# A change to a kernel

A Trainium2 kernel in Tile. Each change is traced through the code before it is run; then its result is given, and at the end why.

## The inputs

From the reference program:

~~~python
D_MODEL = 1024
BATCH = 1
SEQ = 512
DEPTH = 2
CTX_LEN = 256
GRID_W = 64
HEAD_DIM = 64
NA_HEADS = 6
NA_KR = 8
NA_KW = 16
NA_QB = 16
NA_SPAN = NA_QB + NA_KW
SWA_HEADS = 6
SWA_KV_HEADS = 2
SWA_WINDOW = 128
SWA_BLOCK = 128
FNET_GROUPS = 4
FNET_GROUP_DIM = 64
NA_WIDTH = NA_HEADS * HEAD_DIM
SWA_WIDTH = SWA_HEADS * HEAD_DIM
SWA_KV_WIDTH = SWA_KV_HEADS * HEAD_DIM
FNET_WIDTH = FNET_GROUPS * FNET_GROUP_DIM
D_MIX = NA_WIDTH + SWA_WIDTH + FNET_WIDTH
D_IN = 3 * NA_WIDTH + SWA_WIDTH + 2 * SWA_KV_WIDTH + FNET_WIDTH
IN_SPLITS = (NA_WIDTH, 2 * NA_WIDTH, 3 * NA_WIDTH, 3 * NA_WIDTH + SWA_WIDTH,
             3 * NA_WIDTH + SWA_WIDTH + SWA_KV_WIDTH, 3 * NA_WIDTH + SWA_WIDTH + 2 * SWA_KV_WIDTH)
D_FF = 256 * ((8 * D_MODEL // 3 + 255) // 256)
N_SUB = 3
N_MOD = 3 * N_SUB
MACARON_WEIGHT = 0.5
ROPE_BASE = 10000.0
RMS_EPS = 1e-6
NEG_INF = -1e30
kernel_name = 'hybrid_natten_swa_fnet_macaron_dit'
_drawn_inputs = setup_inputs
def setup_inputs(seed: int = 0) -> dict:
    key = jax.random.key(seed)
    ks = jax.random.split(key, 14)
    nrm = jax.random.normal
    f32 = jnp.float32
    return {
        'x': nrm(ks[0], (BATCH, SEQ, D_MODEL), f32),
        'c': nrm(ks[1], (BATCH, D_MODEL), f32),
        'ctx': nrm(ks[2], (BATCH, CTX_LEN, D_MODEL), f32),
        'c_ctx': nrm(ks[3], (D_MODEL,), f32),
        'w_mod': nrm(ks[4], (DEPTH, D_MODEL, N_MOD * D_MODEL), f32) * (0.5 * D_MODEL ** -0.5),
        'b_mod': nrm(ks[5], (DEPTH, N_MOD * D_MODEL), f32) * 0.01,
        'g_pre': 1.0 + 0.01 * nrm(ks[6], (DEPTH, N_SUB, D_MODEL), f32),
        'g_post': 1.0 + 0.01 * nrm(ks[7], (DEPTH, N_SUB, D_MODEL), f32),
        'w_ffn_in': nrm(ks[8], (DEPTH, 2, D_MODEL, 2 * D_FF), f32) * D_MODEL ** -0.5,
        'w_ffn_out': nrm(ks[9], (DEPTH, 2, D_FF, D_MODEL), f32) * D_FF ** -0.5,
        'w_in': nrm(ks[10], (DEPTH, D_MODEL, D_IN), f32) * D_MODEL ** -0.5,
        'w_out': nrm(ks[11], (DEPTH, D_MIX, D_MODEL), f32) * D_MIX ** -0.5,
        'na_rpb': nrm(ks[12], (DEPTH, NA_HEADS, 2 * NA_KR - 1, 2 * NA_KW - 1), f32) * 0.1,
        'swa_sink': nrm(ks[13], (DEPTH, SWA_HEADS), f32) * 0.5,
    }
def setup_inputs(seed=0):
    import zlib
    import numpy as np
    out = dict(_drawn_inputs(seed))
    spreads = {}
    factors = {'b_mod': 2.891, 'g_pre': 8.0, 'g_post': 8.0, 'na_rpb': 8.0, 'swa_sink': 8.0}
    for name, (base, spread) in spreads.items():
        noise = np.random.default_rng([zlib.crc32(name.encode()), seed]).standard_normal(out[name].shape)
        drawn = base * np.exp(spread * noise) if base else spread * noise
        out[name] = __import__('jax').numpy.asarray(drawn.astype(out[name].dtype))
    for name, factor in factors.items():
        out[name] = (out[name] * factor).astype(out[name].dtype)
    return out
~~~

## The kernel

This version passes the check below. Parts that the changes do not touch are left out, as marked.

~~~python
import heapq
from contextlib import ExitStack
import numpy as np
import concourse.bass as bass
import concourse.tile as tile
from concourse import mybir
from concourse.masks import make_identity
F32 = mybir.dt.float32
F32R = mybir.dt.float32r
BF16 = mybir.dt.bfloat16
AF = mybir.ActivationFunctionType
ALU = mybir.AluOpType
PSUM = bass.MemoryType.PSUM
D = 1024
KT = 8
NL = 512
NC = 256
NT = NL + NC
DEPTH = 2
DFF = 2816
NPAIR = DFF // 128
CHUNKS = [3, 3, 3, 3, 3, 3, 4]
# ... lines 23 to 25 left out
NEG = -1e30
NA_ST = [0, 64, 192, 256]
NA_SLOT = [(2, 3), (6, 7), (7, 8), (4, 5)]
# ... lines 29 to 38 left out
WIN_ORDER = ["av0", "aq0", "ak0", "av1", "aq1", "ak1", "av2", "aq2", "ak2", "bv", "bk", "bq0", "bq1", "bq2", "fu0", "fu1"]
class Event:
    def __init__(self):
        self.time, self.val, self.waiters = None, None, []
# ... lines 43 to 48 left out
class Sched:
    LAT = 0.15
    def __init__(self):
        self.busy = {}
# ... lines 53 to 56 left out
    def spawn(self, gen, prio=5):
        th = Thread(gen, prio, self.cur.t if self.cur else 0.0)
        self.alive += 1
        self._advance(th)
    def set(self, ev, val=None):
        ev.time, ev.val = (self.cur.t if self.cur else 0.0), val
        ws, ev.waiters = ev.waiters, []
        for th in ws:
            th.t = max(th.t, ev.time + self.LAT)
            self._advance(th, val)
    def rel(self, name, n=1):
        r = self.res[name]
        r.n += n
        t = self.cur.t if self.cur else 0.0
        while r.waiters:
            r.waiters.sort(key=lambda e: (e[0].prio, e[2]))
            th, k, _ = r.waiters[0]
            if r.n < k:
                break
            r.waiters.pop(0)
            r.n -= k
            th.t = max(th.t, t)
            self._advance(th)
    def _advance(self, th, val=None):
        prev, self.cur = self.cur, th
        try:
            while True:
                y = th.gen.send(val)
                val = None
                if y[0] == "op":
                    th.op = y
                    self.ready.append(th)
                    return
                if y[0] == "wait":
                    ev = y[1]
                    if ev.time is None:
                        ev.waiters.append(th)
# ... lines 94 to 97 left out
                elif y[0] == "acq":
                    r = self.res[y[1]]
                    k = y[2] if len(y) > 2 else 1
                    if r.n < k or any(e[0].prio <= th.prio for e in r.waiters):
                        self.nseq = getattr(self, "nseq", 0) + 1
                        r.waiters.append((th, k, self.nseq))
# ... lines 104 to 109 left out
    def run(self):
        n = 0
        while self.ready:
            best = None
            for th in self.ready:
                e = th.op[1]
                s = max(self.busy.get(e, 0.0), th.t + (0.0 if th.eng == e else self.LAT))
                key = (s, th.prio, n)
                if best is None or key[:2] < best[0][:2]:
                    best = (key, th)
            (s, _, _), th = best
            self.ready.remove(th)
            _, eng, dur, fn = th.op[:4]
            extra = th.op[4] if len(th.op) > 4 else 0.0
            r = fn()
            if LOG is not None:
                LOG.append((getattr(getattr(r, "ins", r), "name", None), eng, s, dur, th.gen.gi_code.co_name if th.gen.gi_yieldfrom is None else th.gen.gi_code.co_name + ">" + th.gen.gi_yieldfrom.gi_code.co_name))
            self.busy[eng] = s + dur
            th.t, th.eng, th.op = s + dur + extra, eng, None
            self._advance(th)
            n += 1
def op(eng, dur, fn, extra=0.0):
    return ("op", eng, dur, fn, extra)
def wait(ev):
    return ("wait", ev)
def acq(name, n=1):
    return ("acq", name, n)
def t_dve(n, ap=False):
    return n / 960.0 + (0.13 if ap else 0.07)
def t_act(n, ap=False):
    return n / 1200.0 + (0.18 if ap else 0.09)
def t_mm(n):
    return n / 2400.0
class Prog:
    def __init__(self, tc, d):
        self.tc, self.nc, self.d = tc, tc.nc, d
        self.S = Sched()
    def setup(self, es):
        tc, nc, d = self.tc, self.nc, self.d
        pool = lambda name, bufs, **k: es.enter_context(tc.tile_pool(name=name, bufs=bufs, **k))
        self.cp = pool("const", 1)
        self.rawp = pool("raw", RAW_W + RAW_M)
        self.wp = pool("w", W_BUFS)
# ... lines 153 to 159 stand in the diff
                     ("pb", 8), ("bias", 2), ("po", 1), ("u", 0), ("v", 0), ("mq", 0)):
            self.S.res[n] = Res(k)
        cp = self.cp
        self.xp = pool("x", 1)
        self.dp = pool("spill", 1, space=bass.MemoryType.DRAM)
        self.spill = self.dp.tile([128, KT * NT], F32, name="spill")
        self.new_x()
        hh = cp.tile([128, KT * NT], F32R, name="hh")
        hl = cp.tile([128, KT * NT], F32R, name="hl")
        y = cp.tile([128, KT * NT], F32, name="y")
        self.all = [t.rearrange("p (k t) -> p k t", k=KT) for t in (hh, hl)]
        self.hh, self.hl = [{"c": t[:, :, :NC], "l": t[:, :, NC:]} for t in self.all]
        self.y = [y[:, i * D : i * D + D] for i in range(6)]
        self.yb = y.rearrange("p (t k e) -> p t k e", t=6, k=KT)
        n = 2 * NT
        self.u = [t[:, :n].rearrange("p (c t) -> p c t", c=2) for t in (hh, hl)]
        self.ab = [t[:, n : n + 6 * NL].rearrange("p (t c e) -> p t c e", t=6, c=2) for t in (hh, hl)]
# ... lines 177 to 184 stand in the diff
        nc.vector.memset(self.nhalf, -0.5)
        self.junk = cp.tile([128, D], BF16, name="junk")
        self.gsd = self.dp.tile([6 * DEPTH, D], F32, name="gsd")
        cs = cp.tile([128, KT, 2], F32, name="cs")
        nc.sync.dma_start(out=cs, in_=d["ccol"])
        self.cs = cp.tile([128, KT, 2], F32, name="cs_act")
        nc.scalar.activation(self.cs, cs, AF.Silu)
        self.sink = cp.tile([128, 12], F32, name="sink")
        self.bmod = cp.tile([128, DEPTH, NMOD], F32, name="bmod")
        self.gpre = cp.tile([128, DEPTH * 24], F32, name="gpre")
        self.gpost = cp.tile([128, DEPTH * 24], F32, name="gpost")
        self.mod = {(l, s): cp.tile([128, NMOD], F32, name=f"mod{l}{s}") for l in range(DEPTH) for s in "cl"}
        for t, n_ in ((self.bmod, "bmod"), (self.gpre, "gpre"), (self.gpost, "gpost"), (self.sink, "sink")):
# ... lines 198 to 200 left out
        self.mod_ev = {(l, c): Event() for l in range(DEPTH) for c in range(9)}
        self.H = {}
        self.gate = {l: Event() for l in range(DEPTH)}
    def new_x(self):
        t = self.xp.tile([128, KT * NT], F32, name="x")
        self.x = [t[:, i * D : i * D + D] for i in range(6)]
    def x_dram(self, t, l, sub):
        if (l, sub) == (0, 0):
            return self.d["ctx"][t * 128 : t * 128 + 128] if t < 2 else self.d["x"][t * 128 - NC : t * 128 - NC + 128]
        return self.spill[:, t * D : t * D + D]
    def bank(self):
        p = self.pb.tile([128, 512], F32, name="b")
        return p
    def items(self):
        d = self.d
        out = []
        def ffn(l, f):
            made = di = 0
            for c in range(len(CHUNKS)):
                need = sum(CHUNKS[: c + 1])
                while made < min(need + 1, NPAIR) or made < K_SKEW:
                    ap = [d["w1"][l, f, 2 * made + h] for h in range(2)]
                    if made < NSTD:
                        out.extend((("w1", l, f, 2 * made + h), [ap[h]]) for h in range(2))
                    else:
                        out.append((("ws", l, f, made), ap))
                    made += 1
                for i in range(CHUNKS[c]):
                    out.append((("w2", l, f, di), [d["w2"][l, f, di]]))
                    di += 1
        for l in range(DEPTH):
            ffn(l, 0)
            out.extend((("win", l, i), [d["win"][l, i]]) for i in range(16))
            out.extend((("dft", l, i), [d["dft"][i]]) for i in range(5 if l == 0 else 4))
            out.extend((("wout", l, i), [d["wout"][l, i]]) for i in range(8))
            ffn(l, 1)
        return out
    def weights(self):
        nc, S = self.nc, self.S
        its = self.items()
        self.W = {}
        for k, _ in its:
# ... lines 243 to 246 left out
        loaded = [[Event() for _ in aps] for _, aps in its]
        def loads():
            yield wait(self.start_w)
            for (key, aps), evs in zip(its, loaded):
                for ap, ev in zip(aps, evs):
                    yield acq("raw_w")
                    raw = self.rawp.tile([128, 1024], F32, name="raw")
                    yield op("sp", 1.45, lambda: nc.sync.dma_start(out=raw, in_=ap), 2.0)
                    S.set(ev, raw)
        def slot():
            wh = self.wp.tile([128, 512], F32R, name="wh")
            wl = self.wp.tile([128, 512], F32R, name="wl")
            return wh, wl
        def block(src, w, ev, after):
            yield op("act", t_act(512), lambda: nc.scalar.activation(w[0], src, AF.Copy))
            S.spawn(low(src, w, ev, after), 0)
        def low(src, w, ev, after):
            yield op("dve", t_dve(512), lambda: nc.vector.tensor_tensor(w[1], src, w[0].bitcast(F32), ALU.subtract))
            after()
            S.set(ev, w)
        def tt(o, a, b, f):
            return op("dve", t_dve(512), lambda: nc.vector.tensor_tensor(o, a, b, f))
        def sums(key, evs):
            rg = yield wait(evs[0])
            left = {0: 4, 1: 2}
            def done(*which):
# ... lines 273 to 308 left out
        def split():
            for (key, _), evs in zip(its, loaded):
                if key[0] == "wout" and key[2] == 0:
                    yield wait(self.gate[key[1]])
                if key[0] != "ws":
                    raw = yield wait(evs[0])
                    for i in range(2):
                        yield acq("w")
                        after = (lambda: S.rel("raw_w")) if i else (lambda: None)
# ... lines 318 to 322 left out
    def tile(self, key):
        w = []
        for ev in self.W[key]:
            h = yield wait(ev)
            w.append(h)
        return w
# ... lines 329 to 332 left out
        nc, S, d = self.nc, self.S, self.d
# ... lines 334 to 355 left out
    def first_mods(self):
        nc, S, d = self.nc, self.S, self.d
        ps = []
        yield acq("pb", 5)
        for _ in range(4):
            p = self.bank()
            ps.append(p)
        pt = self.bank()
# ... lines 364 to 367 left out
                w = [self.wp.tile([128, 512], F32, name=n) for n in ("wh", "wl")]
# ... lines 369 to 425 left out
    def rstd(self, a, b):
# ... lines 427 to 432 left out
        R = self.np.tile([128, 1], F32, name="R")
        yield op("pool", 0.47, lambda: nc.gpsimd.tensor_tensor(R, r, self.nhalf, op=ALU.pow))
        return R
    def rows(self, post, streams):
        nc, S = self.nc, self.S
# ... lines 438 to 448 left out
    def chain(self, gi, src, post, pre, out=False):
        nc, S = self.nc, self.S
        s, lo, hi = self.groups[gi]
        prio = self.prio[s, lo, hi]
        tiles = (2 * gi, 2 * gi + 1)
        ready = [Event(), Event()]
        INV = 1.0 / 32.0
        def one(t):
            y, x = self.y[t], lambda: self.x[t]
            if src is not None:
                ss = self.np.tile([128, 2], F32, name="ss")
                sq, zs = [Event(), Event()], [Event(), Event()]
                def half(h):
                    yield wait(src[t, h])
# ... lines 463 to 466 left out
                    rows = yield wait(self.row_ev[post])
# ... lines 468 to 479 left out
                R = yield from self.rstd(ss[:, 0:1], ss[:, 1:2])
# ... lines 481 to 497 left out
            R = yield from self.rstd(s2, None)
# ... lines 499 to 509 left out
        HH, HL = self.all
        fin = [Event() for _ in range(4)]
        yb = self.yb[:, tiles[0] : tiles[0] + 2]
        o = tiles[0] * 128
        def split(j, bank):
            yield wait(self.pre_ev[pre])
            a, sh = self.col["a", pre[0], pre[1], s], self.col["sh", pre[0], pre[1], s]
            for i, k in enumerate((2 * j, 2 * j + 1)):
                src = bank[:, i * 256 : i * 256 + 256].rearrange("p (t e) -> p t e", t=2)
# ... lines 519 to 531 left out
        def turn(j, bank):
            for i in range(2):
                for t in range(2):
                    c = (2 * i + t) * 128
                    r = nc.tensor.transpose(bank[:, c : c + 128], yb[:, t, 2 * j + i, :], self.ident)
            return r
        for j in range(4):
            yield acq("pb")
            bank = self.bank()
# ... lines 541 to 547 left out
        for o, (h, lo) in zip(outs, acts):
            mm(o, lhsT=w[0], rhs=h, start=start, stop=False)
            mm(o, lhsT=w[0], rhs=lo, start=False, stop=False)
        for o, (h, lo) in zip(outs, acts):
# ... lines 552 to 563 left out
    def ffn(self, l, f, streams, nxt):
        nc, S = self.nc, self.S
# ... lines 566 to 570 left out
        N = (NT - o0) // 2
        half = [slice(o0, o0 + N), slice(o0 + N, NT)]
        HH, HL = self.all
        tiles = list(range(0 if has_c else 2, 6))
        NH = len(tiles) // 2
# ... lines 576 to 578 left out
        def evac(i, parts):
# ... lines 580 to 585 left out
            def part(gate, up, banks, lo, n, ready, e):
# ... lines 587 to 612 left out
        ps, ready, left = {}, {}, {}
# ... lines 614 to 620 left out
        def group(gi):
            s, lo, hi = grp3[gi]
# ... lines 623 to 642 left out
        def sums():
# ... lines 644 to 662 left out
            left = {t: 4 * NH for t in places}
# ... lines 664 to 721 left out
        def product(i, out, wname, bname, start):
            w = yield wait(self.W["ws", l, f, i, wname])
            for k in range(4):
                if bname in direct:
                    k0, t = direct[bname]
                    hi, lo = HH[:, k0 + k, half[t]], HL[:, k0 + k, half[t]]
                else:
                    yield wait(tev[bname])
                    hi, lo = (places[bname](j, k, 1)[:, 0, :] for j in range(2))
# ... lines 731 to 733 left out
        def pair7(i):
            yield acq("pb", 3)
            A, B, E = [self.bank()[:, :N] for _ in range(3)]
            e = {n: Event() for n in ("p1", "p2", "p3", "p4", "p5", "p6", "p7", "a1", "a5", "a6", "a7")}
            def out():
# ... lines 739 to 743 left out
                fin = last_half if i == NPAIR - 1 else [Event(), Event()]
# ... lines 745 to 793 left out
            def p(n, o, wname, bname, start, need=None):
                if need:
                    yield wait(e[need])
# ... lines 797 to 815 left out
        def yacc(t, h, p, c, e, prio=None):
# ... lines 817 to 819 left out
            dst = self.y[t][:, h * 512 : h * 512 + 512]
# ... lines 821 to 827 left out
        def down(c):
# ... lines 829 to 831 left out
            def part(bank, t, h, ks, rel):
# ... lines 833 to 840 left out
            if not last:
                for h in range(2):
                    for t in tiles:
                        yield acq("pb")
                        bank = self.bank()
# ... lines 846 to 871 left out
        for c in range(len(CHUNKS)):
            need = sum(CHUNKS[: c + 1])
# ... lines 874 to 879 left out
    def mix(self, l, ctx_out, nxt):
        nc, S, d = self.nc, self.S, self.d
# ... lines 882 to 888 left out
        done = {n: Event() for n in names}
        T = {}
        def tables():
# ... lines 892 to 899 left out
            for n in ("bq0", "bq1", "bq2", "bk"):
                yield wait(done[n])
            S.rel("q", 2)
        tab = Event()
        S.spawn(tables(), 1)
        def evac(name, pl, pc, rels):
# ... lines 906 to 918 left out
            if n2 in ("av", "bv"):
                offs = [0, 128] + [NC + o for o in ((0, 128, 256, 384, 64, 192, 320) if n2 == "av" else (0, 128, 256, 384))]
                dst = self.va[:, :, int(name[2]) * 128 : int(name[2]) * 128 + 128] if n2 == "av" else self.vb
                for i in range(0, len(offs), 3):
                    part = offs[i : i + 3]
# ... lines 924 to 931 left out
            if n2 in ("bq", "bk"):
                yield wait(tab)
# ... lines 934 to 937 left out
                yield op("dve", t_dve(NL), lambda: nc.vector.tensor_tensor(tm, tm, self.sin, ALU.mult))
                yield op("dve", t_dve(NL), lambda: nc.vector.tensor_tensor(q, q, self.cos, ALU.mult))
                yield op("dve", t_dve(NL), lambda: nc.vector.tensor_tensor(q, q, tm, ALU.add))
                S.rel("q")
            S.set(done[name])
        O = {(s, k): Event() for s in "lc" for k in range(KT)}
        fnet_done = Event()
        fin_u = [Event() for _ in range(2)]
        def u_split(c, outs):
            for src, lo, hi in reversed(list(zip(outs, (NC, 0), (NT, NC)))):
                yield op("act", t_act(hi - lo), lambda: nc.scalar.activation(self.u[0][:, c, lo:hi], src, AF.Copy))
                yield op("dve", t_dve(hi - lo), lambda: nc.vector.tensor_tensor(
                    self.u[1][:, c, lo:hi], src, self.u[0][:, c, lo:hi].bitcast(F32), ALU.subtract))
            S.rel("pb", len(outs))
            S.set(fin_u[c])
        def out_split(s, kt, ps, rels, gate=None):
            if gate is not None:
                yield wait(gate)
            hh, hl = self.hh[s][:, kt, :], self.hl[s][:, kt, :]
            n = NL if s == "l" else NC
            yield op("act", t_act(n), lambda: nc.scalar.activation(hh, ps, AF.Copy))
            yield op("dve", t_dve(n), lambda: nc.vector.tensor_tensor(hl, ps, hh.bitcast(F32), ALU.subtract))
# ... lines 960 to 962 left out
        def fnet():
# ... lines 964 to 967 left out
            yield op("sp", 0.4, lambda: nc.sync.dma_start(out=cs_raw[:, :256], in_=d["cs64"]), 2.0)
# ... lines 969 to 971 left out
            yield op("act", t_act(256), lambda: nc.scalar.activation(csh, cs_raw[:, :256], AF.Copy))
            yield op("dve", t_dve(256), lambda: nc.vector.tensor_tensor(csl, cs_raw[:, :256], csh.bitcast(F32), ALU.subtract))
# ... lines 974 to 976 left out
            fin = {}
            def ab_split(tt, pb, e):
                v = pb.rearrange("p (c e) -> p c e", c=2)
                yield op("act", t_act(512), lambda: nc.scalar.activation(self.ab[0][:, tt], v, AF.Copy))
                yield op("dve", t_dve(512), lambda: nc.vector.tensor_tensor(self.ab[1][:, tt], v, self.ab[0][:, tt].bitcast(F32), ALU.subtract))
# ... lines 982 to 988 left out
            for tt in [2, 3, 4, 5] + ([0, 1] if ctx_out else []):
                yield acq("pb")
                pb = self.bank()
                for c in range(2):
                    yield op("pe", 3 * t_mm(256), lambda: one(tt, c, pb[:, c * 256 : c * 256 + 256]))
                fin[tt] = Event()
                S.spawn(ab_split(tt, pb, fin[tt]), 1)
            S.rel("q")
            wi = 0
            for s, tts, n in [("l", [2, 3, 4, 5], NL)] + ([("c", [0, 1], NC)] if ctx_out else []):
                po = []
                for _ in range(2):
                    yield acq("pb")
                    p = self.bank()
                    po.append(p)
                k = off = 0
                total = len(tts) * 2
                for j, tt in enumerate(tts):
# ... lines 1007 to 1009 left out
                    yield wait(fin[tt])
                    for part in range(2):
                        wh, wl = self.cut(w, off, n)
                        off += n
                        def prod(c):
                            ah, al = (t[:, tt, c, part * 128 : part * 128 + 128] for t in self.ab)
                            o = po[c][:, :n]
                            nc.tensor.matmul(o, lhsT=ah, rhs=wh, start=(k == 0), stop=False)
                            nc.tensor.matmul(o, lhsT=ah, rhs=wl, start=False, stop=False)
                            return nc.tensor.matmul(o, lhsT=al, rhs=wh, start=False, stop=(k == total - 1))
                        for c in range(2):
                            yield op("pe", 3 * t_mm(n), lambda: prod(c))
                        k += 1
                    if off == 1024:
                        S.rel("w", 2)
                        off = 0
# ... lines 1026 to 1081 stand in the diff
                yield acq("pb")
                po["t"] = self.bank()
# ... lines 1084 to 1183 stand in the diff
                        kt = t + (3 if kind == "b" else 0)
                        s, lo, n = ("c", 0, NC) if kind == "c" else ("l", NC, NL)
                        q = T[f"aq{kt}" if kt < 3 else f"bq{kt - 3}"][:, lo : lo + n]
                        src = po["t"][:, :n]
                        if kind == "a":
                            yield op("act", t_act(n), lambda: nc.scalar.activation(nat(q), perm(src), AF.Copy))
                        else:
                            yield op("act", t_act(n), lambda: nc.scalar.activation(q, src, AF.Copy))
                        S.rel("pb")
                        S.rel("po")
                        yield from out_split(s, kt, q, [], fnet_done)
                    S.spawn(finish(), 1)
            S.set(self.gate[l])
            yield acq("mq")
            for _ in range(W_BUFS):
                yield acq("u")
                S.rel("w")
            for _ in range(4):
                yield acq("v")
                S.rel(self.vslots.pop(0))
        yield acq("pb", 6)
        pcs, pls = [], []
        for i in range(4):
            if i % 2 == 0:
                pc = self.bank()
            pcs.append(pc[:, i % 2 * NC : i % 2 * NC + NC])
            pls.append(self.bank())
        alldone = Event()
        left = [len(grp3)] * 4
        def group(gi):
            s, lo, hi = grp3[gi]
            yield wait(self.H[l, 1, grp3[gi]])
            for i in range(4):
# ... lines 1217 to 1220 left out
                yield from self.proj(w, [grp3[gi]], [pcs[i] if s == "c" else pls[i][:, lo:hi]])
                S.rel(lock)
                left[i] -= 1
                if left[i] == 0:
# ... lines 1225 to 1231 left out
        def slots(n):
            for _ in range(n):
                yield acq("w")
                S.rel("u")
        def vslots(name):
            yield acq(name)
            self.vslots.append(name)
            S.rel("v")
        self.vslots = []
        for n in "ssgg":
            S.spawn(vslots(n), -1)
# ... lines 1243 to 1246 left out
        for i in range(4, 16):
# ... lines 1248 to 1250 left out
            outs = [self.bank()]
            if wc:
                outs.append(self.bank()[:, :NC])
            if i >= 14:
                fu.append(outs)
# ... lines 1256 to 1263 left out
        tiles = list(range(0 if ctx_out else 2, 6))
        order = [6, 7, 0, 1, 2, 3, 4, 5]
        evs = {(t, h): Event() for t in tiles for h in range(2)}
        S.spawn(self.rows(nxt[0], "cl" if ctx_out else "l"), 0)
        for gi in range(tiles[0] // 2, 3):
            S.spawn(self.chain(gi, evs, *nxt), self.prio[self.groups[gi]])
        HH, HL = self.all
        def ycopy(t, lo, n, bank, e):
# ... lines 1272 to 1275 left out
        def outp(t, bank, n, tile0, rel):
            per = 512 // n
            for i, k in enumerate(order):
                yield wait(O["c" if t < 2 else "l", k])
                hi = tile0 + i // per
                w = yield wait(self.W["wout", l, hi // 2][hi % 2])
# ... lines 1282 to 1286 left out
        for q in range(2):
            for t in tiles:
                yield acq("pb")
                bank = self.bank()
                yield from outp(t, bank, 256, 4 * q, t == tiles[-1])
                S.spawn(ycopy(t, 256 * q, 256, bank, evs[t, 0] if q else None), 2)
        for t in tiles:
            yield acq("pb")
            bank = self.bank()
            yield from outp(t, bank, 512, 8, t == tiles[-1])
            S.spawn(ycopy(t, 512, 512, bank, evs[t, 1]), 1 + 0.01 * t)
        for n in names:
            if n[:2] not in ("av", "bv", "fu"):
                S.rel("g")
    def run(self, es):
        nc, S, d = self.nc, self.S, self.d
        self.setup(es)
        groups = self.groups = [("c", 0, 256), ("l", 0, 256), ("l", 256, 512)]
        self.prio = {g: 1 + 0.1 * i for i, g in enumerate(groups)}
        subs = [(l, s) for l in range(DEPTH) for s in range(3)]
        self.H = {(l, s, g): Event() for l, s in subs for g in groups}
        self.pre_ev = {k: Event() for k in subs}
        self.post_ev = {k: Event() for k in subs}
        self.start_w, self.start_m = Event(), Event()
        self.x_ev = [Event() for _ in range(6)]
        self.spilled = {(l, s, t): Event() for l, s in subs for t in range(6)}
        self.xback = {(l, s, t): Event() for l, s in subs for t in range(6)}
        self.row_ev, self.row_left = {k: Event() for k in subs}, {}
        cb = self.cb
        def start():
            for t in range(6):
                yield op("sp", 1.45, lambda: nc.sync.dma_start(out=self.x[t], in_=self.x_dram(t, 0, 0)), 2.0)
                S.set(self.x_ev[t])
            yield wait(self.start_w)
            yield op("sp", 2.9, lambda: nc.sync.dma_start(out=cb, in_=d["cb"]), 2.0)
            yield op("act", 1.8, lambda: nc.scalar.activation(cb, cb, AF.Silu))
            S.set(self.start_m)
        def main():
            for l in range(DEPTH):
                last = l == DEPTH - 1
                yield from self.ffn(l, 0, "cl", ((l, 0), (l, 1)))
                yield from self.mix(l, not last, ((l, 1), (l, 2)))
                yield from self.ffn(l, 1, "l" if last else "cl", ((l, 2), None if last else (l + 1, 0), last))
        S.spawn(self.first_mods(), 0)
        S.spawn(start(), 1)
        self.weights()
        S.spawn(self.mods(), 9)
        for k in subs:
            S.spawn(self.make_pre(*k), 8)
            S.spawn(self.make_post(*k), 8)
        for gi, g in enumerate(groups):
            S.spawn(self.chain(gi, None, None, (0, 0)), self.prio[g])
        S.spawn(main(), 5)
        with self.tc.manual_schedule():
            S.run()
        assert S.alive == 0, "blocked threads"
def _layout(x, c, ctx, c_ctx, w_mod, b_mod, g_pre, g_post, w_ffn_in, w_ffn_out, w_in, w_out, na_rpb, swa_sink):
    f = np.float32
    A = lambda t: np.ascontiguousarray(t)
    o = {}
    o["x"], o["ctx"] = A(x[0]), A(ctx[0])
    both = np.stack([c[0], c_ctx])
    o["ccol"] = A(both.reshape(2, KT, 128).transpose(2, 1, 0))
    o["cb"] = A(np.broadcast_to(both[None], (128, 2, D)))
    o["wmod0"] = A(w_mod[0][:, : 2 * D].reshape(KT, 128, 2, D).transpose(0, 2, 1, 3)).reshape(16, 128, D)
    o["wmodT"] = A(w_mod.transpose(0, 2, 1)).reshape(DEPTH, NMOD, 128, D)
    o["bmod"] = A(b_mod.reshape(DEPTH, NMOD, 128).transpose(2, 0, 1))
    o["gpre"] = A(g_pre.reshape(DEPTH * 3 * KT, 128).T)
    o["gpost"] = A(g_post.reshape(DEPTH * 3 * KT, 128).T)
    o["sink"] = A(np.broadcast_to(swa_sink.reshape(1, 12), (128, 12)))
    o["w1"] = A(w_ffn_in.reshape(DEPTH, 2, KT, 128, 2, NPAIR, 128).transpose(0, 1, 5, 4, 3, 2, 6)).reshape(DEPTH, 2, 2 * NPAIR, 128, D)
    w2 = w_ffn_out.reshape(DEPTH, 2, NPAIR, 128, 2, 512)
    tiles, k0 = [], 0
    for n in CHUNKS:
        tiles.append(w2[:, :, k0 : k0 + n].transpose(0, 1, 4, 2, 3, 5).reshape(DEPTH, 2, n, 2, 128, 512))
        k0 += n
    o["w2"] = A(np.concatenate(tiles, axis=2).transpose(0, 1, 2, 4, 3, 5)).reshape(DEPTH, 2, NPAIR, 128, D)
    e = np.arange(128)
    pairs = lambda base, t: np.concatenate([base + t * 64 + np.arange(64), base + (3 + t) * 64 + np.arange(64)])
    col = {"bv": BV + e, "bk": BK + e, "fu0": FU + e, "fu1": FU + 128 + e}
    for t in range(3):
        col[f"aq{t}"], col[f"ak{t}"], col[f"av{t}"], col[f"bq{t}"] = t * 128 + e, 384 + t * 128 + e, 768 + t * 128 + e, pairs(BQ, t)
    cols = [col[n] for n in WIN_ORDER]
    o["win"] = A(np.stack([w_in[:, :, cc].reshape(DEPTH, KT, 128, 128).transpose(0, 2, 1, 3).reshape(DEPTH, 128, D) for cc in cols], axis=1))
    rows = np.concatenate([np.arange(384)] + [pairs(384, t) for t in range(3)] + [np.arange(768, 1024)])
    wo = w_out[:, rows].reshape(DEPTH, KT, 128, D)[:, [6, 7, 0, 1, 2, 3, 4, 5]]
    quarters = wo[..., :512].reshape(DEPTH, 2, 4, 128, 2, 256).transpose(0, 4, 1, 3, 2, 5).reshape(DEPTH, 4, 128, D)
    halves = wo[..., 512:].reshape(DEPTH, 4, 2, 128, 512).transpose(0, 1, 3, 2, 4).reshape(DEPTH, 4, 128, D)
    o["wout"] = A(np.concatenate([quarters, halves], axis=1))
    jb = np.arange(4)[:, None, None, None, None]
    qc = np.arange(16)[None, :, None, None, None]
    qr = np.arange(8)[None, None, :, None, None]
    ks = np.arange(32)[None, None, None, :, None]
    kr = np.arange(8)[None, None, None, None, :]
    kst = np.array([0, 8, 24, 32])[:, None, None, None, None]
    qcol, kcol = jb * 16 + qc, kst + ks
    ws = np.clip(qcol - 8, 0, 48)
    ok = (kcol >= ws) & (kcol < ws + 16)
    ro = np.broadcast_to(kr - qr + 7, (4, 16, 8, 32, 8))
# ... lines 1386 to 1392 stand in the diff
    p = np.arange(128)
    ang = (pos[(p % 64) // 32] * inv[p % 16][:, None]).astype(f)
# ... lines 1395 to 1403 stand in the diff
        return np.cos(a) * s, np.sin(a) * s
    C, S = cs(64, 1 / 8.0)
    z = np.zeros((64, 64))
    bd = lambda M: np.block([[M, z], [z, M]])
    o["cs64"] = np.concatenate([bd(C), bd(S)], axis=1).astype(f)
    C, S = cs(NL, NL ** -0.5)
    big = np.concatenate([C, -S], axis=1).reshape(4, 128, D)
    C, S = cs(NC, NC ** -0.5)
    small = np.concatenate([C, -S], axis=1).reshape(2, 128, 512).transpose(1, 0, 2).reshape(1, 128, D)
    o["dft"] = np.concatenate([big, small]).astype(f)
    return o
def build(nc, arrays):
    from contextlib import ExitStack
    d = {n: nc.dram_tensor(n, a.shape, mybir.dt.from_np(a.dtype), kind="ExternalInput").ap() for n, a in arrays.items()}
    d["out"] = nc.dram_tensor("out", (NL, D), F32, kind="ExternalOutput").ap()
    with tile.TileContext(nc) as tc:
        with ExitStack() as es:
            Prog(tc, d).run(es)
def kernel(x, c, ctx, c_ctx, w_mod, b_mod, g_pre, g_post, w_ffn_in, w_ffn_out, w_in, w_out, na_rpb, swa_sink):
    import concourse.bacc as bacc
    from concourse.bass_utils import run_bass_kernel_spmd
    arrays = _layout(*(np.asarray(a) for a in (x, c, ctx, c_ctx, w_mod, b_mod, g_pre, g_post, w_ffn_in, w_ffn_out, w_in, w_out, na_rpb, swa_sink)))
# ... lines 1426 to 1429 left out
    return np.ascontiguousarray(out).reshape(1, NL, D)
~~~

## The check

Each version is built for the chip and then run in the instruction-level simulator with its race detector on. The run must end, and the outputs must be finite and agree with the reference within bounds. A version can fail by a data race, a semaphore race, a deadlock, NaN or inf, wrong values, a read of memory that it has not written, or a refusal by the build. The simulator fills memory that was never written with NaN and refuses most reads of bytes that still belong to an earlier tile. Tile gives a tile its slot at its first write; tiles of one tag take their slots in the order in which the code first writes them, while other ready work may be reordered; a deadlock over slots is found when the kernel is built.

## Change 1, to the kernel above

~~~diff
--- before.py
+++ after.py
@@ -153,7 +153,7 @@
         self.gp = pool("g", G_BUFS)
         self.sp = pool("s", S_BUFS)
         self.qp = pool("q", Q_BUFS)
-        self.tp = pool("tiny", 4)
+        self.tp = pool("tiny", 8)
         self.np = pool("norm", 6)
         self.pb = pool("pb", 8, space=PSUM)
         for n, k in (("w", W_BUFS), ("raw_w", RAW_W), ("raw_m", RAW_M), ("g", G_BUFS), ("s", S_BUFS), ("q", Q_BUFS),
@@ -177,8 +177,8 @@
         self.va = y[:, : 9 * 384].rearrange("p (s e) -> p s e", s=9)
         self.vb = y[:, 9 * 384 : 9 * 384 + 6 * 128].rearrange("p (s e) -> p s e", s=6)
         o = 9 * 384 + 6 * 128
-        self.bias = [y[:, o : o + 512], y[:, o + 512 : o + 1024]]
-        self.swm = y[:, o + 2 * NL : o + 2 * NL + 640]
+        self.bias = [y[:, o : o + 768], y[:, o + 768 : o + 1536]]
+        self.swm = y[:, o + 1536 : o + 1920]
         self.ident = cp.tile([128, 128], F32, name="ident")
         make_identity(nc, self.ident)
         self.nhalf = cp.tile([128, 1], F32, name="nhalf")
@@ -1026,56 +1026,73 @@
                 for c in range(2):
                     S.spawn(out_split(s, 6 + c, po[c][:, :n], ["pb"]), 1)
             S.set(fnet_done)
-        def softmax(ps, add, init, P, lo, hi, sink, after):
-            for i, p in enumerate(ps):
-                a, b = lo + i * 512, min(hi, lo + i * 512 + 512)
+        def head(P, pt, reads, init, n, sink, gotten):
+            for c, w, src, add in reads:
                 mx = self.tp.tile([128, 1], F32, name="mx")
-                yield op("dve", t_dve(b - a, i > 0 or sink is not None), lambda: nc.vector.tensor_tensor_reduce(
-                    P[:, a:b], p[:, : b - a], add[:, a - lo : b - lo], 1.0, init, ALU.add, ALU.max, mx))
+                yield op("dve", t_dve(w, not isinstance(init, float)), lambda: nc.vector.tensor_tensor_reduce(
+                    P[:, c : c + w], src, add, 1.0, init, ALU.add, ALU.max, mx))
                 init = mx
-            after()
+            gotten()
             nm = self.tp.tile([128, 1], F32, name="nm")
             yield op("dve", 0.07, lambda: nc.vector.tensor_scalar(nm, mx, -1.0, None, ALU.mult))
-            e = hi
+            e = n
             if sink is not None:
-                yield op("pool", 0.1, lambda: nc.gpsimd.tensor_copy(P[:, hi : hi + 1], sink))
-                e = hi + 1
+                yield op("pool", 0.1, lambda: nc.gpsimd.tensor_copy(P[:, n : n + 1], sink))
+                e = n + 1
             sm = self.tp.tile([128, 1], F32, name="sm")
-            yield op("act", t_act(e - lo, True), lambda: nc.scalar.activation(P[:, lo:e], P[:, lo:e], AF.Exp, bias=nm, accum_out=sm))
+            yield op("act", t_act(e, True), lambda: nc.scalar.activation(P[:, :e], P[:, :e], AF.Exp, bias=nm, accum_out=sm))
             rc = self.tp.tile([128, 1], F32, name="rc")
             yield op("dve", 0.08, lambda: nc.vector.reciprocal(rc, sm))
-            yield op("dve", t_dve((hi - lo) // 2, True), lambda: nc.vector.tensor_scalar(P[:, lo:hi], P[:, lo:hi], rc, None, ALU.mult))
-        def unit(slot, smm, add, init, lo, hi, sink, cols, vs, po, where, after, fin):
-            nb = (hi - lo + 511) // 512
+            yield op("dve", t_dve(n // 2, True), lambda: nc.vector.tensor_scalar(P[:, :n], P[:, :n], rc, None, ALU.mult))
+            for i in range(0, n // 128, 4):
+                blocks = range(i, min(i + 4, n // 128))
+                yield acq("pb")
+                pb = self.bank()
+                def turn():
+                    for j, b in enumerate(blocks):
+                        r = nc.tensor.transpose(pb[:, j * 128 : j * 128 + 128], P[:, b * 128 : b * 128 + 128], self.ident)
+                    return r
+                yield op("pe", 0.11 * len(blocks), turn)
+                m = len(blocks) * 128
+                dst = pt[i // 4][:, :m]
+                if S.busy["act"] <= S.busy["dve"]:
+                    yield op("act", t_act(m), lambda: nc.scalar.activation(dst, pb[:, :m], AF.Copy))
+                else:
+                    yield op("dve", t_dve(m), lambda: nc.vector.tensor_copy(dst, pb[:, :m]))
+                S.rel("pb")
+        def unit(kind, nb, mms, reads, n, sinks, vs, wide, po, cols, after, fin):
             yield acq("pb", nb)
             ps = [self.bank() for _ in range(nb)]
-            for n, q, k, o in smm:
-                dst = ps[(o - lo) // 512][:, (o - lo) % 512 : (o - lo) % 512 + n]
-                yield op("pe", 4 * t_mm(n), lambda: nc.tensor.matmul(dst, lhsT=q, rhs=k, start=True, stop=True))
-            if slot is None:
-                P = self.wp.tile([128, 512], F32, name="wh")
-                pt = [self.wp.tile([128, 512], F32, name="wl")]
-            else:
-                P = (self.sp if slot == "s" else self.gp).tile([128, NT], F32, name=slot)
-                pt = [self.wp.tile([128, 512], F32, name=n) for n in ("wh", "wl")]
-            add_ap = yield from add()
-            def rel():
-                S.rel("pb", nb)
-                after()
-            yield from softmax(ps, add_ap, init, P, lo, hi, sink, rel)
-            for i in range(0, len(cols), 4):
-                part = cols[i : i + 4]
-                yield acq("pb")
-                pb = self.bank()
-                for j, o in enumerate(part):
-                    yield op("pe", 0.11, lambda: nc.tensor.transpose(pb[:, j * 128 : j * 128 + 128], P[:, o : o + 128], self.ident))
-                n = len(part) * 128
-                dst = pt[i // 4][:, :n]
-                if S.busy["act"] <= S.busy["dve"]:
-                    yield op("act", t_act(n), lambda: nc.scalar.activation(dst, pb[:, :n], AF.Copy))
+            def scores():
+                for b, c, w, q, k in mms:
+                    r = nc.tensor.matmul(ps[b][:, c : c + w], lhsT=q, rhs=k, start=True, stop=True)
+                return r
+            yield op("pe", sum(4 * t_mm(m[2]) for m in mms), scores)
+            yield from tables_ready(kind, after)
+            pts, done2 = [], [Event(), Event()]
+            left = [2]
+            def gotten():
+                left[0] -= 1
+                if left[0] == 0:
+                    S.rel("pb", nb)
+                    if kind == "a":
+                        S.rel("bias")
+            def run(h, P, pt):
+                sink = sinks[h]
+                rd = [(c, w, ps[b][:, o : o + w], add) for c, w, b, o, add in reads[h]]
+                yield from head(P, pt, rd, NEG if sink is None else sink, n, sink, gotten)
+                S.set(done2[h])
+            for h in range(2):
+                if wide is None:
+                    P = self.wp.tile([128, 512], F32, name="wh")
+                    pt = [self.wp.tile([128, 512], F32, name="wl")]
                 else:
-                    yield op("dve", t_dve(n), lambda: nc.vector.tensor_copy(dst, pb[:, :n]))
-                S.rel("pb")
+                    P = (self.sp if wide[h] == "s" else self.gp).tile([128, NT], F32, name=wide[h])
+                    pt = [self.wp.tile([128, 512], F32, name=nm) for nm in ("wh", "wl")]
+                pts.append(pt)
+                S.spawn(run(h, P, pt), 3)
+            for e in done2:
+                yield wait(e)
             if "ev" not in po:
                 po["ev"] = Event()
                 yield acq("po")
@@ -1084,100 +1101,93 @@
                 S.set(po["ev"])
             else:
                 yield wait(po["ev"])
-            out = po["t"][where]
             def pv():
-                for j, v in enumerate(vs):
-                    r = nc.tensor.matmul(out, lhsT=v, rhs=pt[j // 4][:, j % 4 * 128 : j % 4 * 128 + 128], start=(j == 0), stop=(j == len(vs) - 1))
+                for j in range(n // 128):
+                    for h in range(2):
+                        r = nc.tensor.matmul(po["t"][64 * h : 64 * h + 64, cols], lhsT=vs[h][j],
+                                             rhs=pts[h][j // 4][:, j % 4 * 128 : j % 4 * 128 + 128],
+                                             start=(j == 0), stop=(j == n // 128 - 1))
                 return r
-            yield op("pe", 0.22 * len(vs), pv)
-            S.rel("u")
-            if slot is not None:
-                self.vslots.append(slot)
-                S.rel("v")
+            yield op("pe", 0.25 * (n // 128), pv)
+            S.rel("u", 2)
+            if wide is not None:
+                self.vslots.extend(wide)
+                S.rel("v", 2)
             S.set(fin)
-        bias_ev = [Event() for _ in range(24)]
+        bias_ev = [Event() for _ in range(12)]
         def biases():
             yield wait(tab)
             for b in self.bias:
-                yield op("pool", 0.3, lambda: nc.gpsimd.memset(b[:, 256:], 0.0))
+                yield op("pool", 0.3, lambda: nc.gpsimd.memset(b[:, 256:512], 0.0))
             S.set(zero_ev)
-            for u in range(24):
+            for u in range(12):
                 yield acq("bias")
                 b = self.bias[u % 2]
-                yield op("sp", 0.4, lambda: nc.sync.dma_start(out=b[:, :256], in_=d["bias"][l, u // 4, u % 4]), 2.0)
-                S.set(bias_ev[u], b)
+                yield op("sp", 0.73, lambda: nc.sync.dma_start(
+                    out=b.rearrange("p (h k) -> p h k", h=3)[:, 0:3:2], in_=d["bias"][l, u // 4, u % 4]), 2.0)
+                S.set(bias_ev[u])
         zero_ev = Event()
-        zero = self.bias[0][:, 256:]
-        nothing = lambda: None
+        zero = self.bias[0][:, 256:512]
+        def tables_ready(kind, u):
+            yield wait(bias_ev[u] if kind == "a" else zero_ev)
         def attention():
             S.spawn(biases(), 0)
             for kind, ts in [("a", (0, 1, 2))] + ([("c", (0, 1, 2))] if ctx_out else []) + [("b", (0, 1, 2))] + ([("c", (3, 4, 5))] if ctx_out else []):
                 for t in ts:
                     po = {}
-                    need = {"a": [f"aq{t}", f"ak{t}", f"av{t}"], "b": [f"bq{t}", "bk", "bv"]}.get(kind)
-                    if need is None:
-                        need = [f"aq{t}", f"ak{t}", f"av{t}"] if t < 3 else [f"bq{t - 3}", "bk", "bv"]
-                    for n in need:
-                        yield wait(done[n])
+                    near = kind == "a" or kind == "c" and t < 3
+                    need = [f"aq{t}", f"ak{t}", f"av{t}"] if near else [f"bq{t % 3}", "bk", "bv"]
+                    for nm in need:
+                        yield wait(done[nm])
                     fins = []
-                    for hp in range(2):
-                        rows = slice(64 * hp, 64 * hp + 64)
-                        for j in range(2 if kind == "c" else 4):
-                            yield acq("u")
-                            vslot = None
-                            if kind == "b":
-                                yield acq("v")
-                                vslot = self.vslots.pop(0)
-                            fin = Event()
-                            fins.append(fin)
-                            after = nothing
-                            sink, init = None, NEG
-                            if kind == "a":
-                                h = 2 * t + hp
-                                u = h * 4 + j
-                                q, k = T[f"aq{t}"], T[f"ak{t}"]
-                                qq = q[rows, NC + j * 128 : NC + j * 128 + 128]
-                                st = NC + NA_ST[j]
-                                smm = [(256, qq, k[rows, st : st + 256], 0), (256, qq, k[rows, :NC], 256)]
-                                lo, hi = 0, 512
-                                vs = [self.va[:, sl, h * 64 : h * 64 + 64] for sl in NA_SLOT[j] + (0, 1)]
-                                def add(u=u):
-                                    b = yield wait(bias_ev[u])
-                                    return b
-                                after = lambda: S.rel("bias")
-                            elif kind == "c":
-                                lo, hi = 0, NC
-                                if t < 3:
-                                    q, k = T[f"aq{t}"], T[f"ak{t}"]
-                                    vs = [self.va[:, sl, t * 128 + hp * 64 : t * 128 + hp * 64 + 64] for sl in (0, 1)]
-                                else:
-                                    q, k = T[f"bq{t - 3}"], T["bk"]
-                                    vs = [self.vb[:, sl, hp * 64 : hp * 64 + 64] for sl in (0, 1)]
-                                    h = 3 * hp + t - 3
-                                    sink = init = self.sink[:, l * 6 + h : l * 6 + h + 1]
-                                smm = [(256, q[rows, j * 128 : j * 128 + 128], k[rows, :NC], 0)]
-                                def add():
-                                    yield wait(zero_ev)
-                                    return zero
+                    q, k = T[need[0]], T[need[1]]
+                    R = [slice(0, 64), slice(64, 128)]
+                    hq = [2 * t, 2 * t + 1] if near else [t % 3, 3 + t % 3]
+                    sinks = [None, None] if near else [self.sink[:, l * 6 + h : l * 6 + h + 1] for h in hq]
+                    va = lambda h, sl: self.va[:, sl, hq[h] * 64 : hq[h] * 64 + 64] if near else self.vb[:, sl, h * 64 : h * 64 + 64]
+                    for j in range(2 if kind == "c" else 4):
+                        yield acq("u", 2)
+                        wide = None
+                        if kind == "b":
+                            yield acq("v", 2)
+                            wide = [self.vslots.pop(0) for _ in range(2)]
+                        fin = Event()
+                        fins.append(fin)
+                        q0 = j * 128 + (0 if kind == "c" else NC)
+                        qq = [q[r, q0 : q0 + 128] for r in R]
+                        ctx = [k[r, :NC] for r in R]
+                        if kind == "a":
+                            st = NC + NA_ST[j]
+                            lat = [k[r, st : st + 256] for r in R]
+                            buf = self.bias[(4 * t + j) % 2]
+                            nb, n = 2, 512
+                            mms = [(0, 0, 256, qq[0], lat[0]), (1, 0, 256, qq[1], ctx[1]),
+                                   (0, 256, 256, qq[0], ctx[0]), (1, 256, 256, qq[1], lat[1])]
+                            reads = [[(0, 512, h, 0, buf[:, 256 * h : 256 * h + 512])] for h in range(2)]
+                            sl = NA_SLOT[j]
+                            vs = [[va(0, x) for x in sl + (0, 1)], [va(1, x) for x in (0, 1) + sl]]
+                        elif kind == "c":
+                            nb, n = 2, 256
+                            mms = [(h, 0, 256, qq[h], ctx[h]) for h in range(2)]
+                            reads = [[(0, 256, h, 0, zero)] for h in range(2)]
+                            vs = [[va(h, x) for x in (0, 1)] for h in range(2)]
+                        else:
+                            j0, j1 = max(j - 1, 0), min(j + 2, 4)
+                            w = (j1 - j0) * 128
+                            lat = [k[r, NC + j0 * 128 : NC + j1 * 128] for r in R]
+                            n = w + 256
+                            m0 = (j0 - j + 1) * 128
+                            add = self.swm[:, m0 : m0 + w]
+                            if w == 256:
+                                nb = 2
+                                mms = [(h, o, 256, qq[h], kk[h]) for o, kk in ((0, lat), (256, ctx)) for h in range(2)]
+                                reads = [[(0, w, h, 0, add), (w, 256, h, 256, zero)] for h in range(2)]
                             else:
-                                q, k = T[f"bq{t}"], T["bk"]
-                                h = 3 * hp + t
-                                sink = init = self.sink[:, l * 6 + h : l * 6 + h + 1]
-                                qq = q[rows, NC + j * 128 : NC + j * 128 + 128]
-                                b0 = NC + j * 128
-                                smm = [(256, qq, k[rows, :NC], 128), (128, qq, k[rows, b0 : b0 + 128], 384)]
-                                if j > 0:
-                                    smm.append((128, qq, k[rows, b0 - 128 : b0], 0))
-                                if j < 3:
-                                    smm.append((128, qq, k[rows, b0 + 128 : b0 + 256], 512))
-                                lo, hi = (128 if j == 0 else 0), (512 if j == 3 else 640)
-                                slot = {0: 1 + j, 128: 0, 256: 1, 384: 2 + j, 512: 3 + j}
-                                vs = [self.vb[:, slot[o], hp * 64 : hp * 64 + 64] for o in range(lo, hi, 128)]
-                                def add(lo=lo, hi=hi):
-                                    yield wait(tab)
-                                    return self.swm[:, lo:hi]
-                            cols = list(range(lo, hi, 128))
-                            S.spawn(unit(vslot, smm, add, init, lo, hi, sink, cols, vs, po, (rows, slice(j * 128, j * 128 + 128)), after, fin), 3)
+                                nb = 4
+                                mms = [(h, 0, w, qq[h], lat[h]) for h in range(2)] + [(2 + h, 0, 256, qq[h], ctx[h]) for h in range(2)]
+                                reads = [[(0, w, h, 0, add), (w, 256, 2 + h, 0, zero)] for h in range(2)]
+                            vs = [[va(h, x) for x in list(range(2 + j0, 2 + j1)) + [0, 1]] for h in range(2)]
+                        S.spawn(unit(kind, nb, mms, reads, n, sinks, vs, wide, po, slice(j * 128, j * 128 + 128), 4 * t + j, fin), 3)
                     def finish(fins=fins, po=po, t=t, kind=kind):
                         for e in fins:
                             yield wait(e)
@@ -1386,7 +1396,7 @@
     co = np.broadcast_to(np.clip(kcol - qcol + 15, 0, 30), (4, 16, 8, 32, 8))
     b = na_rpb[:, :, ro, co]
     b = np.where(np.broadcast_to(ok, ro.shape), b, np.array(NEG, na_rpb.dtype))
-    o["bias"] = A(b.reshape(DEPTH, 6, 4, 128, 256))
+    o["bias"] = A(b.reshape(DEPTH, 3, 2, 4, 128, 256).transpose(0, 1, 3, 4, 2, 5))
     t = np.arange(NL)
     inv = (f(10000.0) ** (-np.arange(16, dtype=f) / f(16))).astype(f)
     pos = np.stack([(t // 64).astype(f), (t % 64).astype(f)])
@@ -1395,9 +1405,9 @@
     o["cos"] = A(np.cos(ang.astype(np.float64)).astype(f))
     o["sin"] = A((np.sin(ang.astype(np.float64)) * np.where(p % 32 < 16, -1.0, 1.0)[:, None]).astype(f))
     q, k = np.arange(128)[:, None], np.arange(128)[None, :]
-    m = np.zeros((128, 640), f)
+    m = np.zeros((128, 384), f)
     m[:, :128] = np.where(k >= q, 0.0, NEG)
-    m[:, 512:] = np.where(k <= q, 0.0, NEG)
+    m[:, 256:] = np.where(k <= q, 0.0, NEG)
     o["swm"] = m
     def cs(n, s):
         a = 2 * np.pi * ((np.arange(n)[:, None] * np.arange(n)[None, :]) % n) / n
~~~

### Trace

1. The hunks in order.
- `tiny` goes from 4 to 8 slots per tag.
- `self.bias` becomes two 768-wide views of `y`, and `swm` becomes 384 wide.
- `softmax` becomes `head` and takes over the transposes. `unit` now handles both heads of a query block: 2 or 4 `pb` banks, two `wh`/`wl` pairs, optional `s`/`g` tiles, `u` and `v` by twos, and one `pv`.
- `bias_ev` shrinks to 12, with a strided DMA. `attention` builds `mms`, `reads` and `vs`.
- `_layout` reorders `bias` and shortens `swm`.

2. Carve of `y`, 8*768 = 6144 columns. `va` takes 3456 and `vb` 768, so `o` = 4224. The bias views are 4224:4992 and 4992:5760, and `swm` is 5760:6144. It ends exactly at 6144 with no overlap.

3. Bias bytes. The host array becomes (2,3,2,4,128,256), then `transpose(0, 1, 3, 4, 2, 5)` gives (2,3,4,128,2,256). `d["bias"][l, u // 4, u % 4]` is 128x2x256. The destination view with h=3, sliced `0:3:2`, picks thirds 0 and 2, also 128x2x256. The middle third is written only by `memset(b[:, 256:512], 0.0)`. `zero` is that third of buffer 0, so later DMAs leave it zero.

4. Kind "a". Head 0: bank 0 holds latent scores in 0:256 and context in 256:512; it adds `buf[:, 0:512]` = bias, zero. Head 1: bank 1 holds context then latent; it adds `buf[:, 256:768]` = zero, bias. The V order is `sl + (0, 1)` for head 0 and `(0, 1) + sl` for head 1. The reversed layout is followed on both sides.

5. Kind "b". j=0: j0,j1 = 0,2, w=256, m0=128, mask 128:384 = own, next. j=1: 0,3, w=384, m0=0, whole mask. j=3: 2,4, w=256, m0=0, prev, own. The host fills `m[:, :128]` and `m[:, 256:]`, which matches. For w=256, context lies at bank column 256 and at P column 256. For w=384, context sits in banks 2 and 3 and goes to P 384:640. The sink goes to P[:, 640] of a 768-wide tile. V slots for j=1 are 2,3,4,0,1: five blocks, equal to n//128. The old slot of the own block was 2+j, so the numbering agrees.

6. Kind "c". n=256, one bank per head, `zero` 256 wide. With t>=3 the sink lands at column 256 of a 512-wide P. `hq` is [t%3, 3+t%3], as the old `3 * hp + t - 3` gave. Sink and V indices match.

7. Do the score matmuls collide? Heads use partitions 0:64 and 64:128, hence different row tiles, and are now emitted alternately. The Trainium skill on PSUM says that different row tiles may not write one bank at once. Every entry of `mms` sends head h to bank h or 2+h, so no bank receives both row tiles. That closes it.

8. Does `pv` lose partial sums? For j=0 both heads issue `start=True` into one bank, then both accumulate. The PSUM page of the Trainium skill puts the clear at bank x written quadrants. Head 0 writes partitions 0:64 and head 1 writes 64:128, so the two open groups touch different quadrants. Other units use the same bank with other columns, but each `pv` is emitted whole, so their groups are complete or not begun when a clear comes. Finished data is not erased.

9. Can a bias buffer be overwritten early? `gotten` releases "bias" after both heads have read. DMA u+2 goes to buffer u%2, and it would be wrong if unit u+1 released first. Units get `pb` in arrival order at equal priority. Scores, and then heads, enter `ready` in that order, with `s` no later for u; ties keep the earlier entry. `bias_ev[u]` is also set before `bias_ev[u+1]`. So u's two reads are emitted before u+1's second. Twelve acquires meet twelve releases.

10. Waits. Old kind "b" waited on `tab`; it now waits on `zero_ev`, which `biases` sets after `yield wait(tab)` and after the memsets. `bias_ev` also follows the memsets. No table is read before it is written. The load of `swm` is in left-out lines; both sides are 384 wide.

11. Scheduler deadlock over `pb`? A unit wants up to 4 of 8 at once. Possible holders meanwhile include the `po` bank (1), `fnet` outputs (2) and a waiting `outp` (1); these leave 4. `fnet` outputs go away without attention. Heads release score banks without needing another bank: head 0 may queue for a transpose bank, but head 1's read needs none. Other holders are in left-out lines.

12. `u` and `v`. Both are taken in twos and returned in twos; `vslots` holds 4 entries, `pop(0)` twice follows `acq("v", 2)`, and `extend` precedes `rel`. The closing loop takes W_BUFS and 4, which all come back. `acq("u", 2)` can merely wait longer while slots trickle in; the amounts passed to `slots` are left out.

13. Slots of `tiny`. For "b" at most 4 heads are live, with at most two `mx` each, so 8 suffice. For "a", two bias buffers keep about four heads before the reads. For "c", banks keep up to three or four pairs, and an `nm` that is ready beats a newcomer's read. `nm` and `sm` bridge VectorE and ScalarE, but per head VectorE has the longer work (read, scale), so ScalarE does not lag far. The old depth was 4 with comparable head concurrency; the depth has doubled. W_BUFS is not shown, so this stays the least certain place. Growth in space is small.

14. Operands. `tensor_tensor_reduce` has one PSUM input and one SBUF input. The transposes are fp32 with 128x128 blocks and at most 512 columns. `pt[1]` is unwritten for n=512 and never read, since `j // 4` stays 0. The closures `scores`, `turn` and `pv` run while their generator is suspended, and `va` is used at once; no late binding bites. `finish` waits on all fins of its `t` before overwriting q.

15. Weighing. No printed line yields a fault. The riskiest new access is the interleaved two-head accumulation in `po["t"]`, closed by `po["t"][64 * h : 64 * h + 64, cols]` lying in separate quadrants. Some risk remains of a slot or bank deadlock hidden in left-out counts. The forecast is a pass.

Verdict before the run: it passes the check (chance of passing: 80 in 100).

### Result

The version passed the check.

## Why change 1 passed

A near version failed with a data race:

~~~text
PsumBankConflict: PSUM bank conflict (core 0): PE WRITE(b_7212) and the earlier PE WRITE(b_7212) both use PSUM bank 3, partitions 0-31, and nothing orders them: the earlier instruction is PE instruction #3952 and engine PE is only synchronized with PE instructions through #3921. PSUM collision: two Tensor Engine matmuls from different row tiles (stationary operands at SBUF partitions 0 and 64, tiling mode 64x128) write the same PSUM bank quadrant (partitions 0-127 and 0-127) without ordering. The PE array runs different row tiles of one tiling mode concurrently; on trn2 this is NRT error 1004 (PSUM_COLLISION) at 4 or more fp32 columns per matmul and silently wrong sums at 1-2 columns.
[cut]
~~~

From that version to this one:

~~~diff
--- before.py
+++ after.py
@@ -1176,9 +1176,15 @@
                             w = (j1 - j0) * 128
                             lat = [k[r, NC + j0 * 128 : NC + j1 * 128] for r in R]
-                            nb, n = 3, w + 256
-                            mms = [(2, 0, 256, qq[0], ctx[0]), (1, 0, w, qq[1], lat[1]),
-                                   (0, 0, w, qq[0], lat[0]), (2, 256, 256, qq[1], ctx[1])]
+                            n = w + 256
                             m0 = (j0 - j + 1) * 128
-                            reads = [[(0, w, h, 0, self.swm[:, m0 : m0 + w]), (w, 256, 2, 256 * h, zero)] for h in range(2)]
+                            add = self.swm[:, m0 : m0 + w]
+                            if w == 256:
+                                nb = 2
+                                mms = [(h, o, 256, qq[h], kk[h]) for o, kk in ((0, lat), (256, ctx)) for h in range(2)]
+                                reads = [[(0, w, h, 0, add), (w, 256, h, 256, zero)] for h in range(2)]
+                            else:
+                                nb = 4
+                                mms = [(h, 0, w, qq[h], lat[h]) for h in range(2)] + [(2 + h, 0, 256, qq[h], ctx[h]) for h in range(2)]
+                                reads = [[(0, w, h, 0, add), (w, 256, 2 + h, 0, zero)] for h in range(2)]
                             vs = [[va(h, x) for x in list(range(2 + j0, 2 + j1)) + [0, 1]] for h in range(2)]
                         S.spawn(unit(kind, nb, mms, reads, n, sinks, vs, wide, po, slice(j * 128, j * 128 + 128), 4 * t + j, fin), 3)
~~~

The rule, stated by the message and by the Trainium skill's PSUM page: two TensorE writes from different row tiles of one tiling mode must not hit one PSUM bank quadrant unordered. Head 0's operands lie on partitions 0:64 and head 1's on 64:128, so their score matmuls are different row tiles, and `scores` emits them with nothing ordering them.

The near version put `(2, 0, 256, qq[0], ctx[0])` and `(2, 256, 256, qq[1], ctx[1])` into bank 2 of `nb = 3`. Disjoint columns do not help, since the rule goes by bank and quadrant. The message names stationary operands at partitions 0 and 64 writing `b_7212`; in the near version these two are the only score matmuls of different heads in one bank, and each writes all 128 partitions, as the message says.

Here, with w == 256, head h writes only `ps[h]`. With w == 384, it writes `ps[h]` and `ps[2 + h]`. Kinds "a" and "c" keep one head per bank as well.

`pv` does share a bank between heads. However, its stationary V blocks span all 128 partitions, and the outputs `64 * h : 64 * h + 64` are different column tiles, which the skill page allows in one bank. Their `start=True` clears reach different quadrants, so neither head's sum is lost. The same page states that a collision can end with status 1004 or silently wrong sums; neither version's chip run is shown, so that is not run.

The trace in hindsight. The forecast was right. Step 7 decided it: "Every entry of `mms` sends head h to bank h or 2+h", which is exactly what the near version broke. Step 8 closes the other place where heads share a bank.

The carve recounts to 6144, and the w=384 case to n = 640 with five V blocks.

Steps 11, 12 and 13 rested partly on left-out counts such as W_BUFS and on guesses about other bank holders and engine pace. Step 9's emission order was reasoned rather than shown. The pass settles for this build that no slot or bank deadlock arises.

To carry over. When matmuls of two heads on partitions 0:64 and 64:128 are emitted together, check that no PSUM bank quadrant receives both row tiles, even at disjoint columns. Outputs of full-height operands on disjoint quadrants are a separate case and may share a bank.
